# A change to a kernel

A Trainium2 kernel in Tile for eight cores. Each change is traced through the code before it is run; then its result is given, and at the end why.

## The inputs

From the reference program:

~~~python
D_MODEL = 1024
BATCH = 1
SEQ = 256
DEPTH = 2
CHUNK = 64
D_MIX = D_MODEL
D_POOL = D_MIX // 2
POOL_WINDOWS = (2, 4, 8, 16)
N_POOL_GROUPS = len(POOL_WINDOWS)
POOL_GROUP = D_POOL // N_POOL_GROUPS
D_MLSTM = D_MIX - D_POOL
N_MLSTM_HEADS = 4
MLSTM_HEAD_DIM = D_MLSTM // N_MLSTM_HEADS
CONV_WIDTH = 4
D_IN = D_POOL + 4 * D_MLSTM + 2 * N_MLSTM_HEADS
D_FF_DENSE = ((8 * D_MODEL // 3 + 127) // 128) * 128
N_EXPERTS = 8
TOP_K = 2
D_FF_EXPERT = 7 * D_MODEL // 2
N_DENSE_LAYERS = (DEPTH + 1) // 2
N_MOE_LAYERS = DEPTH // 2
ALPHA = (2 * DEPTH) ** 0.25
BETA = (8 * DEPTH) ** -0.25
LN_EPS = 1e-5
kernel_name = "hybrid_pool_mlstm_moe_deepnorm"
~~~

The reference program's inputs, by name, type and shape, before any split over the cores:

~~~text
x: bfloat16 [1, 256, 1024]
w_in: bfloat16 [2, 1024, 2568]
b_gates: bfloat16 [2, 8]
conv_w: bfloat16 [2, 4, 1024]
conv_b: bfloat16 [2, 1024]
pool_w: bfloat16 [2, 4, 128, 128]
pool_scale: bfloat16 [2, 512]
mlstm_g: bfloat16 [2, 512]
w_out: bfloat16 [2, 1024, 1024]
ln1_g: bfloat16 [2, 1024]
ln1_b: bfloat16 [2, 1024]
ln2_g: bfloat16 [2, 1024]
ln2_b: bfloat16 [2, 1024]
wg_dense: bfloat16 [1, 1024, 2816]
wu_dense: bfloat16 [1, 1024, 2816]
wd_dense: bfloat16 [1, 2816, 1024]
w_router: bfloat16 [1, 1024, 8]
b_router: bfloat16 [1, 8]
wg_exp: bfloat16 [1, 8, 1024, 3584]
wu_exp: bfloat16 [1, 8, 1024, 3584]
wd_exp: bfloat16 [1, 8, 3584, 1024]
~~~

## The kernel

This version passes the check below. Parts that the changes do not touch are left out, as marked.

~~~python
from concourse import mybir
import concourse.bass as bass
AF = mybir.ActivationFunctionType
ALU = mybir.AluOpType
AX = mybir.AxisListType
bf = mybir.dt.bfloat16
f32 = mybir.dt.float32
i32 = mybir.dt.int32
M8 = ("core_a", "core_b", "hbm")
ALPHA = 4.0 ** 0.25
EPS = 1e-5
LNEXP = "natural_log_exp_and_others"
GROUPS = [list(range(8))]
PUMPS = (0, 1, 14, 3, 21, 0, 5)
def input_shard_spec():
    return {
        "w_out": (None, None, M8),
        "wg_dense": (None, None, M8),
        "wu_dense": (None, None, M8),
        "wd_dense": (None, M8, None),
        "wg_exp": (None, None, None, "hbm"),
        "wu_exp": (None, None, None, "hbm"),
        "wd_exp": (None, None, "hbm", None),
    }
def kernel(tc, ins, outs):
    nc = tc.nc
    out = outs[0]
    V, S, G, T, SP = nc.vector, nc.scalar, nc.gpsimd, nc.tensor, nc.sync
    pid = nc.partition_id()
    hh = pid // 2
    pp = pid % 2
    NOSYNC = mybir.DependencyInfo(mybir.DependencyClass.NoSync, mybir.DependencyReason.DATA)
    SYNC = mybir.DependencyInfo(mybir.DependencyClass.Sync, mybir.DependencyReason.DATA)
    import contextlib
    es = contextlib.ExitStack()
    with es:
        cp = es.enter_context(tc.sbuf_pool(name="const", bufs=1))
        wp = es.enter_context(tc.sbuf_pool(name="wts", bufs=1))
        ap_ = es.enter_context(tc.sbuf_pool(name="act", bufs=1))
        tp = es.enter_context(tc.sbuf_pool(name="tmp", bufs=1))
        def ctile(shape, dt, name):
            return cp.tile(shape, dt, name=name)
        def act4(shape, dt, name):
            return ap_.tile(shape, dt, name=name, tag="act4", bufs=5)
        def tmp(shape, dt, name, tag=None, bufs=1):
            return tp.tile(shape, dt, name=name, tag=tag or name, bufs=bufs)
        queue, later, gates, free = [], [], [], []
        def load(dst, src, eng=SP):
            i = eng.dma_start(out=dst, in_=src)
            depth = 6 if len(queue) < 9 or free else 4
            if len(queue) >= depth:
                tc.add_manual_dep(i.ins, queue[-depth].ins.name, SYNC, reason="throttle")
            for g in gates:
                tc.add_manual_dep(i.ins, g.ins.name, SYNC, reason="exchange first")
            gates.clear()
            queue.append(i)
            return i
        def pump(n, gate=None):
            for _ in range(min(n, len(later))):
                load(*later.pop(0)())
            if gate is not None:
                gates.append(gate)
        x = ins["x"]
        xtok = act4([128, 2, 1024], bf, "xtok")
        for b in range(2):
            load(xtok[:, b], x[0, b * 128:(b + 1) * 128, :], (SP, S)[b])
        gw = ctile([128, 2, 8, 8], bf, "gw")
        def load_gw(l):
            load(gw[:, l], ins["w_in"][l].rearrange("(k p) f -> p k f", p=128)[:, :, 2560:2568])
        E0 = wp.tile([128, 8, 512], bf, name="E0", tag="s0")
        E1 = wp.tile([128, 8, 512], bf, name="E1", tag="s1")
        E2 = wp.tile([128, 4, 8, 128], bf, name="E2", tag="e2")
        def win(l, col):
            return ins["w_in"][l].rearrange("(k p) f -> p k f", p=128)[:, :, bass.ds(hh * 128 + col, 128)]
        def load_win(l, E):
            load(E[:, :, 0:128], win(l, 512))
            load(E[:, :, 128:256], win(l, 1024))
            load_gw(l)
            load(E[:, :, 256:384], win(l, 1536))
            load(E2[:, l], win(l, 0))
            load(E[:, :, 384:512], win(l, 2048))
        load_win(0, E0)
        def load_wout(l):
            load(E2[:, 2 + l], ins["w_out"][l].rearrange("(k p) f -> p k f", p=128))
        load_wout(0)
        parC = ctile([96, 128], bf, "parC")
        parL = ctile([64, 128], bf, "parL")
        bgraw = ctile([128, 16], bf, "bgraw")
        pw = ctile([128, 2, 128], bf, "pw")
        S.dma_start(out=parC[0:64], in_=ins["conv_w"][:, :, :].rearrange("l j (c p) -> (l j c) p", p=128))
        S.dma_start(out=parC[64:80], in_=ins["conv_b"][:, :].rearrange("l (c p) -> (l c) p", p=128))
        S.dma_start(out=parC[80:88], in_=ins["pool_scale"][:, :].rearrange("l (c p) -> (l c) p", p=128))
        S.dma_start(out=parC[88:96], in_=ins["mlstm_g"][:, :].rearrange("l (c p) -> (l c) p", p=128))
        S.dma_start(out=bgraw[:], in_=ins["b_gates"][:, :].flatten().partition_broadcast(128))
# ... lines 95 to 97 left out
        def bank(shape, dt, name):
            return pA.tile(shape, dt, name=name, tag="b", bufs=7)
        def warm(n, t=None):
            if n:
                t = t if t is not None else pA.tile([128, 512], f32, name="wm", tag="f", bufs=1)
                for _ in range(n):
                    T.matmul(t[:], zerob[:, 0:128], zerob[:], start=True, stop=True)
# ... lines 105 to 111 left out
        dif = ctile([128, 384], f32, "dif")
        iota = ctile([128, 256], f32, "iota")
        iotab = ctile([128, 256], bf, "iotab")
        tri = ctile([128, 128], f32, "tri")
        trisb = ctile([128, 128], bf, "trisb")
        xd = tmp([128, 2, 128], f32, "xd", "scr", 2)
        maskp = ctile([128, 2, 128], f32, "maskp")
        w4 = ctile([128, 4], f32, "w4")
        wcol = ctile([128, 1], f32, "wcol")
        xT = act4([128, 8, 256], bf, "xT")
        par = ctile([128, 160], f32, "par")
        hsel = ctile([128, 24], f32, "hsel")
# ... lines 124 to 127 left out
        hgb = ctile([128, 8], f32, "hgb")
        cw = lambda l, j, qk: hsel[:, l * 8 + j * 2 + qk: l * 8 + j * 2 + qk + 1]
        pcol = lambda i, l, k: par[:, i * 16 + l * 8 + k: i * 16 + l * 8 + k + 1]
        def sel_gates(l, V=V):
            V.tensor_copy(gsel[:, l].rearrange("p k (t o) -> p k t o", o=1), gw[:, l].rearrange("p k (t c) -> p k t c", c=4)[:, :, :, bass.ds(hh, 1)])
        def make_diag(l, V=V):
            for qk in range(2):
                for j in range(4):
                    V.tensor_scalar(diag[:, l, qk, j], identb[:], cw(l, j, qk), None, ALU.mult)
        ET = mybir.EngineType
        with tc.manual_schedule(engines={ET.PE, ET.DVE, ET.Pool}):
            V.memset(ident[:], 1.0)
            V.memset(zerob[:], 0.0)
            warm(6)
            G.affine_select(out=ident[:], in_=ident[:], pattern=[[1, 128]], compare_op=ALU.is_equal, fill=0.0, base=0, channel_multiplier=-1)
            G.iota(dif[:], pattern=[[1, 384]], base=-128, channel_multiplier=-1, allow_small_or_imprecise_dtypes=True)
            G.iota(iota[:], pattern=[[1, 256]], base=0, channel_multiplier=0, allow_small_or_imprecise_dtypes=True)
            for i, nm in enumerate(("ln1_g", "ln1_b", "ln2_g", "ln2_b")):
                G.dma_start(out=parL[i * 16:(i + 1) * 16], in_=ins[nm][:, :].rearrange("l (c p) -> (l c) p", p=128))
            for l in range(2):
                G.dma_start(out=pw[:, l], in_=ins["pool_w"][l, bass.ds(hh, 1)].rearrange("o c d -> (o c) d"))
            V.memset(ones[:], 1.0)
            V.memset(onesb[:], 1.0)
# ... lines 151 to 153 left out
            V.tensor_copy(identb[:], ident[:])
            V.tensor_scalar(tri[:], dif[:, 128:256], 0.0, None, ALU.is_ge)
            for i in range(2):
                V.tensor_copy(xd[:, i], dif[:, bass.ds(pp * 128 + (1 - i) * 128, 128)])
            V.tensor_scalar(maskp[:], xd[:], 0.0, -1e30, ALU.is_lt, ALU.mult)
            V.memset(zeros[:], 0.0)
            V.tensor_copy(wcol[:], w4[:, bass.ds(hh, 1)])
            for b in range(2):
                pt = bank([128, 8, 128], bf, "ptx")
                for k in range(8):
                    T.transpose(pt[:, k], xtok[:, b, k * 128:(k + 1) * 128], identb[:])
                V.tensor_copy(xT[:, 0:5, b * 128:(b + 1) * 128], pt[:, 0:5])
                S.copy(xT[:, 5:8, b * 128:(b + 1) * 128], pt[:, 5:8])
            sel_gates(0)
            psP = bank([128, 96], bf, "psPar")
            T.transpose(psP[:], parC[:], identb[0:96, 0:96])
            V.tensor_copy(par[:, 64:160], psP[:])
            V.tensor_copy(hsel[:].rearrange("p (m o) -> p m o", o=1), par[:, 64:160].rearrange("p (m c) -> p m c", c=4)[:, :, bass.ds(hh, 1)])
            make_diag(0)
            V.tensor_scalar(ncb[:], hsel[:, 16:20], -1.0, None, ALU.mult)
            V.tensor_copy(bgsel[:].rearrange("p (m o) -> p m o", o=1), bgraw[:].rearrange("p (m c) -> p m c", c=4)[:, :, bass.ds(hh, 1)])
        S.preload_act_table_set(LNEXP)
        cnt = tmp([128, 128], f32, "cnt", "hnm")
        V.tensor_scalar(cnt[:], iota[:, bass.ds(pp * 128, 128)], 1.0, wcol[:, 0:1], ALU.add, ALU.min)
        rcn = tmp([128, 128], f32, "rcn", "so")
        V.reciprocal(rcn[:], cnt[:])
        bt = tmp([128, 2, 128], f32, "bt", "scr", 2)
        V.tensor_scalar(bt[:], xd[:], wcol[:, 0:1], None, ALU.is_lt)
        V.scalar_tensor_tensor(bt[:], xd[:], 0.0, bt[:], ALU.is_ge, ALU.mult)
        for i in range(2):
            V.tensor_tensor(out=bt[:, i], in0=bt[:, i], in1=rcn[:], op=ALU.mult)
        V.tensor_scalar(xd[:], xd[:], 0.0, None, ALU.is_equal)
        band = ctile([128, 2, 128], bf, "band")
        V.tensor_tensor(out=band[:], in0=bt[:], in1=xd[:], op=ALU.subtract)
        def seq_mm(items):
            n = len(items)
            for i, (o, l, r, st) in enumerate(items):
                T.matmul(o, l, r, start=st, stop=i == n - 1, skip_group_check=True)
        stc = ctile([128, 2, 2, 33], bf, "stc")
        G.memset(stc[:], 0.0)
        def exchange(rs, rb, nm, cc, sems, dst, S4):
            rq = tmp([128, 256], bf, "rq" + nm, "rqb")
            S.activation(rq[:], rb[:], AF.Square)
            warm(2)
            p4 = bank([128, 4], f32, "p4" + nm)
            for b in range(2):
                for z, t in enumerate((rb, rq)):
                    T.matmul(p4[:, b * 2 + z:b * 2 + z + 1], t[:, b * 128:(b + 1) * 128], onesb[:, 0:1], start=b == 0 and z == 0, stop=b == 1 and z == 1, skip_group_check=True)
            s4 = tmp([128, 4], f32, "s4" + nm)
            s4i = V.tensor_copy(s4[:], p4[:])
            pump(0, s4i)
            cc.remote_dma_broadcast_einops(dst[:], rs[:], remote_sem=sems[0], repeat="R p t -> S p R t")
            cc.remote_dma_broadcast_einops(S4[:], s4[:], remote_sem=sems[1], repeat="R p t -> S p R t")
            cc.wait_inc(sems[0], 16, acquire=[dst[:]])
            cc.wait_inc(sems[1], 16, acquire=[S4[:]])
        def open_block(outs_, n):
            blk = contextlib.ExitStack()
            cc = blk.enter_context(tc.collective(replica_groups=GROUPS, shared_outs=[o[:] for o in outs_], sems=n))
            return blk, cc
        def stats(S4, zi, nm):
            tot = tmp([128, 4], f32, "tot" + nm)
# ... lines 215 to 217 left out
            V.scalar_tensor_tensor(var[:], t4[:, :, 0], 1.0 / 1024, t4[:, :, 0], ALU.mult, ALU.mult)
            V.tensor_tensor(out=var[:], in0=t4[:, :, 1], in1=var[:], op=ALU.subtract)
            V.tensor_scalar(var[:], var[:], 1.0 / 1024, 0.0, ALU.mult, ALU.max)
            V.tensor_scalar(stc[:, zi, :, 0], t4[:, :, 0], -1.0 / 1024, None, ALU.mult)
# ... lines 222 to 226 left out
            for b in range(2):
                T.matmul(prs_[:, b * 128:(b + 1) * 128], rcol[:, b:b + 1].to_broadcast([128, 128]), ident[:], start=b == 0, stop=b == 1, skip_group_check=True)
            pst_ = bank([33, 256], bf, "pst" + nm)
            for b in range(2):
                T.transpose(pst_[:, b * 128:(b + 1) * 128], stc[:, zi, b], identb[:])
            rstd = tmp([128, 256], f32, "rstd" + nm, "rstd")
            V.tensor_copy(rstd[:], prs_[:])
            st = tmp([33, 256], bf, "st" + nm, "st")
            S.copy(st[:], pst_[:])
            mr = tmp([128, 2], f32, "mr" + nm)
            V.scalar_tensor_tensor(mr[:], t4[:, :, 0], 1.0 / 1024, rcol[:], ALU.mult, ALU.mult)
            return rstd, rcol, st, mr, lastexp
        class After:
            def __init__(self, eng, inst):
                self.eng, self.inst = eng, inst
            def __getattr__(self, name):
                def issue(*a, **k):
                    i = getattr(self.eng, name)(*a, **k)
                    tc.add_manual_dep(i.ins, self.inst.ins.name, NOSYNC, reason="order")
                    return i
                return issue
        def gbcols(i, l, nm, V=V):
            t = tmp([128, 8, 33], bf, "gb" + nm, "gb")
            V.memset(t[:], 0.0)
            for z in range(2):
                V.tensor_copy(t[:, :, 32 * z:32 * z + 1], par[:, (i + z) * 16 + l * 8:(i + z) * 16 + l * 8 + 8].rearrange("p (k o) -> p k o", o=1))
            return t
        def fold(W, n, gb, sc, col, V=V):
            pf = pA.tile([33, 512], f32, name="pf", tag="f", bufs=1)
            for k in range(8):
                T.matmul(pf[:, 0:n], gb[:, k], W[:, k], start=k == 0, stop=k == 7)
            V.tensor_copy(sc[:, col:col + n], pf[:, 0:n])
        def own_norm(rown, rstd, mr, i, l, nm):
            pmr = bank([128, 256], f32, "pmr" + nm)
            for b in range(2):
                T.matmul(pmr[:, b * 128:(b + 1) * 128], mr[:, b:b + 1].to_broadcast([128, 128]), ident[:], start=b == 0, stop=b == 1, skip_group_check=True)
            h = tmp([128, 256], f32, "hown" + nm, "hown", 1)
            V.tensor_tensor(out=h[:], in0=rown[:], in1=rstd[:], op=ALU.mult)
            V.tensor_tensor(out=h[:], in0=h[:], in1=pmr[:], op=ALU.subtract)
            V.tensor_scalar(h[:], h[:], hgb[:, i * 2 + l: i * 2 + l + 1], hgb[:, (i + 1) * 2 + l:(i + 1) * 2 + l + 1], ALU.mult, ALU.add)
            return h
        def mixer(l, XT, E, ln, fill, mid=None, gap=None, pumps=(0, 0)):
            U = E2[:, l]
# ... lines 270 to 273 left out
            psO = bank([128, 128], f32, "psO")
            tk = lambda b: slice(b * 128, (b + 1) * 128)
            main = {"g": [], "q": [], "v": [], "u": [], "o": []}
            for b in range(2):
                for k in range(8):
                    main["g"].append((psG[:, b], XT[:, k, tk(b)], gs[:, k], b == 0 and k == 0))
            for z in range(2):
                for k in range(8):
                    main["q"].append((psQ[:, z], E[:, k, tk(z)], XT[:, k], z == 0 and k == 0))
            for b in range(2):
                for k in range(8):
                    main["v"].append((psV[:, b], XT[:, k, tk(b)], E[:, k, 256:384], b == 0 and k == 0))
            for b in range(2):
                for k in range(8):
                    main["u"].append((psV[:, 2 + b], XT[:, k, tk(b)], U[:, k], False))
            for k in range(8):
                main["o"].append((psO[:], XT[:, k, bass.ds(pp * 128, 128)], E[:, k, 384:512], k == 0))
            def run(items):
                for (o, a, r, s0) in items:
                    T.matmul(o, a, r, start=s0, stop=False, skip_group_check=True)
            fin = lambda o, a, r: T.matmul(o, a, r, start=False, stop=True, skip_group_check=True)
            if ln is None:
                run(main["g"]); run(main["q"])
                rcol = rco = None
            else:
                S4, zi, nm_, sc = ln
                seq = main["g"] + main["q"]
                run(seq[:28])
                rstd, rcol, st, mr_, _ = stats(S4, zi, nm_)
                run(seq[28:])
                for b in range(2):
                    fin(psG[:, b], st[:, tk(b)], sc[:, 640:642])
                for z in range(2):
                    fin(psQ[:, z], sc[:, tk(z)], st[:])
                rco = tmp([128, 1], f32, "rco")
                V.tensor_copy(rco[:], rcol[:, bass.ds(pp, 1)])
                nrco = tmp([128, 1], f32, "nrco")
                V.tensor_scalar(nrco[:], rco[:], -1.0, None, ALU.mult)
                sto = tmp([33, 128], bf, "sto")
                V.tensor_copy(sto[:], st[:, bass.ds(pp * 128, 128)])
            run(main["v"][:8])
            zp = tmp([128, 2, 260], bf, "zp")
            G.memset(zp[:, :, 0:4], 0.0)
            gat = tmp([128, 2, 2], f32, "gat")
# ... lines 318 to 328 left out
            e = tmp([128, 2], f32, "ge")
            V.scalar_tensor_tensor(e[:], gat[:, :, 1], -1.0, gat[:, :, 1], ALU.mult, ALU.min)
            S.activation(e[:], e[:], AF.Exp)
            S.activation(e[:], e[:], AF.Ln, bias=1.0)
            lf = tmp([128, 2], f32, "lf")
            V.scalar_tensor_tensor(lf[:], gat[:, :, 1], 0.0, e[:], ALU.min, ALU.subtract)
            psC = bank([128, 2, 256], f32, "psC")
            for z in range(2):
                for j in range(4):
                    T.matmul(psC[:, z], diag[:, l, z, j], zp[:, z, j + 1:j + 257], start=z == 0 and j == 0, stop=z == 1 and j == 3, skip_group_check=True)
            psB = bank([128, 2], f32, "psB")
            T.matmul(psB[:, 0:1], tri[:], lf[:, 0:1], start=True, stop=False, skip_group_check=True)
            T.matmul(psB[:, 1:2], tri[:], lf[:, 1:2], start=False, stop=False, skip_group_check=True)
            T.matmul(psB[:, 1:2], ones[:], lf[:, 0:1], start=False, stop=True, skip_group_check=True)
            bcol = tmp([128, 2], f32, "bcol")
            V.tensor_copy(bcol[:], psB[:])
            acol = tmp([128, 2], f32, "acol")
            V.tensor_tensor(out=acol[:], in0=gat[:, :, 0], in1=bcol[:], op=ALU.subtract)
            own = bass.ds(pp * 128, 128)
            sg = tmp([128, 384], f32, "sg")
            S.activation(sg[:, 256:384], psC[:, 0, own], AF.Exp, scale=-1.0, bias=ncb[:, 2 * l:2 * l + 1])
            S.activation(sg[:, 0:256], psC[:, 1], AF.Exp, scale=-1.0, bias=ncb[:, 2 * l + 1:2 * l + 2])
            S.activation(sg[:], sg[:], AF.Ln, bias=1.0)
            S.activation(sg[:], sg[:], AF.Exp, scale=-1.0)
            run(main["v"][8:])
            psR = bank([128, 256], f32, "psR")
            for b in range(2):
                T.matmul(psR[:, tk(b)], acol[:, b:b + 1].to_broadcast([128, 128]), ident[:], start=b == 0, stop=b == 1, skip_group_check=True)
            if ln is not None:
                for b in range(2):
                    fin(psV[:, b], st[:, tk(b)], sc[:, 256:384])
            va = tmp([128, 2, 132], bf, "va")
            G.memset(va[:, :, 128:132], 1.0)
# ... lines 362 to 366 left out
            kq = tmp([128, 384], bf, "kq")
            cb = lambda z: hsel[:, 16 + 2 * l + z:17 + 2 * l + z]
            kqi = V.scalar_tensor_tensor(kq[:, 256:384], psC[:, 0, own], cb(0), sg[:, 256:384], ALU.add, ALU.mult)
            mrep = tmp([128, 256], f32, "mrep")
            sci_ = V.tensor_tensor_scan(mrep[:], psR[:], zeros[:], 0.0, ALU.max, ALU.max)
            tc.add_manual_dep(sci_.ins, kqi.ins.name, NOSYNC, reason="order")
            mown = mrep[:, own]
            nm = tmp([128, 2, 128], f32, "nm")
            V.tensor_tensor(out=nm[:], in0=maskp[:], in1=mown.unsqueeze(1).to_broadcast([128, 2, 128]), op=ALU.subtract)
            V.scalar_tensor_tensor(kq[:, 0:256], psC[:, 1], cb(1), sg[:, 0:256], ALU.add, ALU.mult)
            ew = tmp([128, 2, 128], f32, "ew")
# ... lines 378 to 380 left out
            V.tensor_copy(mrow[:], mrep[0:1, own])
            run(main["o"])
            run(main["u"])
            if ln is not None:
                fin(psO[:], sto[:], sc[:, 384:512])
                for b in range(2):
                    fin(psV[:, 2 + b], st[:, tk(b)], sc[:, 512:640])
            psS = bank([128, 2, 128], f32, "psS")
            for i in range(2):
                T.matmul(psS[:, i], kq[:, tk(i)], kq[:, 256:384], start=i == 0, stop=i == 1, skip_group_check=True)
            wt = tmp([128, 2, 128], bf, "wt")
            V.scalar_tensor_tensor(wt[:], psS[:], 128.0 ** -0.5, ew[:], ALU.mult, ALU.mult)
            psM = bank([128, 1], f32, "psMc")
            T.matmul(psM[:], mrow[:], ones[0:1, 0:1], start=True, stop=True)
            em = tmp([128, 1], f32, "em")
            V.tensor_tensor(out=em[:], in0=psM[:], in1=bcol[:, bass.ds(pp, 1)], op=ALU.add)
            V.tensor_scalar(em[:], em[:], -40.0, None, ALU.max)
            S.activation(em[:], em[:], AF.Exp, scale=-2.0)
# ... lines 399 to 402 left out
            ut = tmp([128, 2, 128], bf, "ut")
            so = tmp([128, 128], f32, "so")
            if ln is None:
                i_ = S.activation(so[:], psO[:], AF.Exp, scale=-1.0)
            else:
                i_ = S.activation(so[:], psO[:], AF.Exp, scale=nrco[:, 0:1])
            tc.add_manual_dep(i_.ins, lastew.ins.name, NOSYNC, reason="order")
            S.activation(so[:], so[:], AF.Ln, bias=1.0)
            S.activation(so[:], so[:], AF.Exp, scale=-1.0)
            for b in range(2):
                if ln is None:
# ... lines 414 to 416 left out
                tc.add_manual_dep(i_.ins, lastew.ins.name, NOSYNC, reason="order")
# ... lines 418 to 420 left out
            for i in range(2):
                T.matmul(psD[:], ut[:, i], band[:, i], start=i == 0, stop=i == 1)
            dT = tmp([128, 128], bf, "dT")
            S.copy(dT[:], psD[:])
# ... lines 425 to 440 left out
            S.activation(dn[:], dn[:], AF.Exp, scale=-0.5)
            hn = tmp([128, 128], f32, "hnm")
            V.scalar_tensor_tensor(hn[:], psN[:, 0:128], mv[:, 0:1], so[:], ALU.subtract, ALU.mult)
            yb = tmp([128, 128], bf, "yb")
            V.tensor_scalar(yb[:], hn[:], dn[:, 0:1], None, ALU.mult)
            blks.append(opener())
            psY = bank([128, 128], bf, "psY")
            T.transpose(psY[:], yb[:], identb[:])
            ysl = V.tensor_scalar(ys[:, 1], psY[:], hsel[:, 22 + l:23 + l], None, ALU.mult)
            pump(pumps[0], ysl)
            blk, cc = blks.pop()
            yg = ygs[l]
            cc.remote_dma_broadcast_einops(yg[:], ys[:], remote_sem=cc.sems[0], repeat="R p j t -> S p R j t")
            cc.wait_inc(cc.sems[0], 16, acquire=[yg[:]])
            pump(pumps[1])
            fv = fill() if ln is None else fill(rstd, mr_)
            pX = bank([128, 256], f32, "pX")
            n = 0
            for j in range(2):
                for h in range(4):
                    T.matmul(pX[:].rearrange("p (a t) -> p a t", a=2), E2[:, 2 + l, j * 4 + h], yg[:, 2 * h:2 * h + 2, j], start=n == 0, stop=n == 7)
                    n += 1
            return blk, cc, pX, ((rstd, mr_, fv) if ln is not None else fv)
        xown = tmp([128, 256], f32, "xown")
        xg = tmp([128, 256], f32, "xg")
        V.tensor_copy(xown[:].rearrange("p (o t) -> p o t", o=1), xT[:, bass.ds(pid, 1), :])
        WG = wp.tile([128, 8, 352], bf, name="WG", tag="s2")
        WU = wp.tile([128, 8, 352], bf, name="WU", tag="s3")
        WD = wp.tile([128, 3, 1024], bf, name="WD", tag="s4")
        for z in range(4):
            load(WG[:, 2 * z:2 * z + 2], ins["wg_dense"][0].rearrange("(k p) f -> p k f", p=128)[:, 2 * z:2 * z + 2])
        for z in range(4):
            load(WU[:, 2 * z:2 * z + 2], ins["wu_dense"][0].rearrange("(k p) f -> p k f", p=128)[:, 2 * z:2 * z + 2])
        for z in range(3):
            n = 128 if z < 2 else 96
            load(WD[0:n, z], ins["wd_dense"][0, z * 128:z * 128 + n, :])
        load_gw(1)
        wr = ctile([128, 8, 8], bf, "wr")
        brow = ctile([128, 8], bf, "brow")
        lnrep = ctile([128, 4, 256], bf, "lnrep")
        gwr = ctile([128, 2, 8, 8], f32, "gwr")
        gws = ctile([128, 2, 8], f32, "gws")
        nse = ctile([128, 8], f32, "nse")
        ce = ctile([128, 8], f32, "ce")
        gwo = ctile([128, 9], bf, "gwo")
        gwf = ctile([128, 8], f32, "gwf")
        gwl = ctile([128, 8], bf, "gwl")
        def later_win(l, E):
            for dst, col in ((E[:, :, 0:128], 512), (E[:, :, 128:256], 1024), (E[:, :, 256:384], 1536), (E2[:, l], 0), (E[:, :, 384:512], 2048)):
                later.append(lambda dst=dst, col=col: (dst, win(l, col)))
            later.append(lambda: (E2[:, 2 + l], ins["w_out"][l].rearrange("(k p) f -> p k f", p=128)))
        later_win(1, E1)
        GUW, DW, slot_of = {}, {}, {}
        slots = ["x%d" % i for i in range(10)] + ["s2", "s3", "s4", "s0", "s1", "e2"] + ["x%d" % i for i in range(5)]
        def slot(shape, name):
            if name not in slot_of:
                slot_of[name] = wp.tile(shape, bf, name=name, tag=slots[len(slot_of)])
            return slot_of[name]
        def load_gu(j, z, kh):
            GUW[j] = slot([128, 2, 8, 256], "gu_%d" % j)
            x_, c = j // 7, j % 7
            src = ins[("wg_exp", "wu_exp")[z]][0, bass.ds(hh + 4 * x_, 1), kh * 512:(kh + 1) * 512, c * 256:(c + 1) * 256]
            return GUW[j][:, z, kh * 4:(kh + 1) * 4], src.rearrange("o (k p) f -> p (o k) f", p=128)
        def load_d(j, f):
            h = (j % 2) * 2
            DW[j] = slot([128, 4, 1024], "d_%d" % (j // 2))[:, h:h + 2]
            x_, r = j // 7, (j % 7) * 256 + f * 128
            src = ins["wd_exp"][0, bass.ds(hh + 4 * x_, 1), r:r + 128, :]
            return DW[j][:, f], src.rearrange("o p d -> (o p) d")
        for j in range(14):
            for z in range(2):
                for kh in range(2):
                    later.append(lambda j=j, z=z, kh=kh: load_gu(j, z, kh))
            for f in range(2):
                later.append(lambda j=j, f=f: load_d(j, f))
        SP.dma_start(out=wr[:], in_=ins["w_router"][0].rearrange("(k p) e -> p k e", p=128))
        SP.dma_start(out=brow[:], in_=ins["b_router"][0, :].partition_broadcast(128))
        scf = tmp([33, 704], bf, "scf", "sc")
        gbs = []
        def mid0():
            psL = bank([128, 64], bf, "psL")
            T.transpose(psL[:], parL[:], identb[0:64, 0:64])
            V.tensor_copy(par[:, 0:64], psL[:])
            gbs.append(gbcols(0, 0, "10"))
        def fill0():
            V.tensor_copy(hgb[:].rearrange("p (m o) -> p m o", o=1), par[:, 0:64].rearrange("p (m c) -> p m c", c=8)[:, :, bass.ds(pid, 1)])
            V.tensor_scalar(xg[:], xown[:], ALPHA, hgb[:, 0:1], ALU.mult, ALU.mult)
            fold(WU, 352, gbs[0], scf, 352)
        ygs, blks = {}, []
        ygs[0] = act4([128, 8, 2, 128], bf, "yg0")
        R0 = act4([128, 8, 256], bf, "R0")
        S40 = tmp([128, 8, 4], f32, "S40")
        opener = lambda: open_block([ygs[0], R0, S40], 3)
        blk, cc, pX0, _ = mixer(0, xT, E0, None, fill0, mid0, lambda: fold(WG, 352, gbs[0], scf, 0), pumps=PUMPS[0:2])
        r0 = tmp([128, 256], f32, "r0", "rown", 2)
        rs = tmp([128, 256], bf, "rs0", "rs")
        V.scalar_tensor_tensor(rs[:], pX0[:], hgb[:, 0:1], xg[:], ALU.mult, ALU.add)
        rb = tmp([128, 256], bf, "rb0", "rb")
        V.scalar_tensor_tensor(rb[:], xown[:], ALPHA, pX0[:], ALU.mult, ALU.add)
        r0i = V.scalar_tensor_tensor(r0[:], xown[:], ALPHA, pX0[:], ALU.mult, ALU.add)
        exchange(rs, rb, "0", cc, cc.sems[1:], R0, S40)
        blk.close()
        pump(PUMPS[2])
        def router_params(V):
            for z in range(2):
                V.tensor_tensor(out=gwr[:, z], in0=wr[:], in1=par[:, z * 16 + 8:z * 16 + 16].unsqueeze(2).to_broadcast([128, 8, 8]), op=ALU.mult)
                V.tensor_reduce(gws[:, z], gwr[:, z].rearrange("p k e -> p e k"), axis=AX.X, op=ALU.add)
            pse = bank([128, 2, 8], f32, "pse")
            T.matmul(pse[:].rearrange("p z e -> p (z e)"), ones[:], gws[:].rearrange("p z e -> p (z e)"), start=True, stop=True)
            V.tensor_scalar(nse[:], pse[:, 0], -1.0, None, ALU.mult)
            V.tensor_tensor(out=ce[:], in0=pse[:, 1], in1=brow[:], op=ALU.add)
            V.memset(gwo[:], 1.0)
            V.tensor_copy(gwf[:].rearrange("p (o e) -> p o e", o=1), gwr[:, 0, bass.ds(pid, 1), :])
            V.tensor_copy(gwo[:, 0:8], gwf[:])
            V.tensor_tensor(out=gwl[:], in0=gwf[:], in1=gwo[:, 0:8], op=ALU.subtract)
        warm(4)
        Vl = After(V, r0i)
        sel_gates(1, Vl)
        gb20 = gbcols(2, 0, "20", Vl)
        router_params(Vl)
        make_diag(1, Vl)
        warm(2)
        Vl.tensor_copy(iotab[:], iota[:])
        Vl.tensor_scalar(trisb[:], dif[:, 128:256], 0.0, None, ALU.is_gt)
        FT = [(0, 128), (128, 128), (256, 96)]
        pg = []
        for j, (f0, n) in enumerate(FT):
            p = bank([128, 2, 256], f32, "pg%d" % j)
            pg.append(p)
            for z, W in enumerate((WG, WU)):
                for k in range(8):
                    T.matmul(p[0:n, z], W[:, k, f0:f0 + n], R0[:, k], start=z == 0 and k == 0, stop=False, skip_group_check=True)
            if j == 1:
                rstd0, _, st0, mr0, lexp = stats(S40, 0, "0")
                pre = S.preload_act_table_set("silu_and_others")
                tc.add_manual_dep(pre.ins, lexp.ins.name, NOSYNC, reason="table")
        for j, (f0, n) in enumerate(FT):
            for z in range(2):
                T.matmul(pg[j][0:n, z], scf[:, z * 352 + f0:z * 352 + f0 + n], st0[:], start=False, stop=z == 1, skip_group_check=True)
        at = tmp([128, 3, 256], bf, "at")
        lastsilu = None
        sci = tmp([33, 642], bf, "sci", "sc")
        pfs = bank([33, 130], f32, "pfs")
        for k in range(8):
            T.matmul(pfs[:, 0:128], gb20[:, k], E2[:, 1, k], start=k == 0, stop=False, skip_group_check=True)
        for k in range(8):
            T.matmul(pfs[:, 128:130], gb20[:, k], gsel[:, 1, k], start=False, stop=k == 7, skip_group_check=True)
        for j, (f0, n) in enumerate(FT):
            g = tmp([128, 256], f32, "fg", bufs=2)
            V.tensor_tensor(out=g[0:n], in0=pg[j][0:n, 0], in1=rstd0[0:n], op=ALU.mult)
            gs_ = tmp([128, 256], bf, "gsl", bufs=3)
            lastsilu = S.activation(gs_[0:n], g[0:n], AF.Silu)
            u_ = tmp([128, 256], bf, "gup", bufs=2)
# ... lines 594 to 596 left out
        tc.add_manual_dep(pre.ins, lastsilu.ins.name, NOSYNC, reason="table")
        After(S, pre).copy(sci[:, 512:642], pfs[:])
        pf = [bank([128, 2, 256], f32, "pfd%d" % i) for i in range(4)]
        for j, (f0, n) in enumerate(FT):
            for d in range(8):
                T.matmul(pf[d // 2][:, d % 2], WD[0:n, j, d * 128:(d + 1) * 128], at[0:n, j], start=j == 0 and d % 2 == 0, stop=j == 2 and d % 2 == 1, skip_group_check=True)
        h0 = own_norm(r0, rstd0, mr0, 0, 0, "0")
        hg0 = tmp([128, 256], f32, "hg0", "xg")
# ... lines 605 to 608 left out
        pump(0, fsl)
        pump(PUMPS[3])
        fr = act4([128, 8, 256], bf, "fr")
        R2 = act4([128, 8, 256], bf, "R2")
        S42 = tmp([128, 8, 4], f32, "S42")
        blk, cc = open_block([fr, R2, S42], 3)
        cc.remote_dma_broadcast_einops(fr[:], fs[:], remote_sem=cc.sems[0], rearrange="R p S t -> S p R t")
        cc.wait_inc(cc.sems[0], 16, acquire=[fr[:]])
        fold(E1, 512, gb20, sci, 0)
        pa = bank([128, 256], f32, "pa")
        for r in range(8):
# ... lines 620 to 625 left out
        r2i = V.scalar_tensor_tensor(r2[:], h0[:], ALPHA, pa[:], ALU.mult, ALU.add)
        exchange(rs2, rb2, "2", cc, cc.sems[1:], R2, S42)
        blk.close()
        pump(PUMPS[4])
        warm(3)
        def fill1(rs_, m_):
            h = own_norm(r2, rs_, m_, 2, 0, "2")
            warm(4)
            return h
        ygs[1] = act4([128, 8, 2, 128], bf, "yg1")
        RT = act4([128, 8, 148], f32, "RT")
        opener = lambda: open_block([ygs[1], RT], 2)
        blk, cc, pX1, (_, _, x1) = mixer(1, R2, E1, (S42, 1, "2", sci), fill1, None, lambda: warm(5), pumps=PUMPS[5:7])
        selT = ctile([128, 2, 32], bf, "selT")
        selB = ctile([128, 2, 32], bf, "selB")
# ... lines 641 to 643 left out
        for b in range(2):
            V.tensor_scalar(selT[:, b], dif[:, bass.ds(pid * 32 + 128 - 128 * b, 32)], 0.0, None, ALU.is_equal)
            V.tensor_copy(selB[:, b, b * 16:(b + 1) * 16], s16[:])
        gm = ctile([128, 128], f32, "gm")
# ... lines 648 to 655 left out
        rl1 = tmp([128, 256], bf, "rl1", "rs")
        V.tensor_tensor(out=rl1[:], in0=r1[:], in1=rb1[:], op=ALU.subtract)
        r1q = tmp([128, 256], bf, "r1q", "rqb")
        S.activation(r1q[:], rb1[:], AF.Square)
# ... lines 660 to 663 left out
        for b in range(2):
            bs = slice(b * 128, (b + 1) * 128)
            T.matmul(pl[:, b, 0:9], rb1[:, bs], gwo[:], start=b == 0, stop=False, skip_group_check=True)
            T.matmul(pl[:, b, 0:8], rb1[:, bs], gwl[:], start=False, stop=False, skip_group_check=True)
            T.matmul(pl[:, b, 9:10], r1q[:, bs], onesb[:, 0:1], start=False, stop=False, skip_group_check=True)
            T.matmul(pl[:, b, 0:9], rl1[:, bs], gwo[:], start=False, stop=b == 1, skip_group_check=True)
        rt = tmp([128, 148], f32, "rt")
        S.copy(rt[:, 0:128].bitcast(bf), ptk[:].rearrange("p b d -> p (b d)"))
        rtl = V.tensor_copy(rt[:, 128:148], pl[:].rearrange("p b s -> p (b s)"))
        pump(0, rtl)
        cc.remote_dma_broadcast_einops(RT[:], rt[:], remote_sem=cc.sems[1], repeat="R p f -> S p R f")
        cc.wait_inc(cc.sems[1], 16, acquire=[RT[:]])
        blk.close()
        free.append(True)
        pump(len(later))
        for i, nm in enumerate(("ln1_g", "ln1_b", "ln2_g", "ln2_b")):
            SP.dma_start(out=lnrep[:, i], in_=ins[nm][1].rearrange("(q f) -> q f", q=4).unsqueeze(1).to_broadcast([4, 32, 256]))
        ps.close()
        pB = es.enter_context(tc.psum_pool(name="psB", bufs=1, reuse_waits="tile"))
        gu = [pB.tile([128, 2, 256], f32, name="gu%d" % i) for i in range(4)]
        yq = [pB.tile([128, 512], f32, name="yq%d" % i) for i in range(4)]
# ... lines 685 to 691 left out
        V.tensor_tensor(out=vr[:], in0=mu[:], in1=mu[:], op=ALU.mult)
        V.scalar_tensor_tensor(vr[:], tot[:, :, 9], 1.0 / 1024, vr[:], ALU.mult, ALU.subtract)
        V.tensor_scalar(vr[:], vr[:], 0.0, None, ALU.max)
        S.activation(vr[:], vr[:], AF.Ln, bias=epsc[:, 0:1])
# ... lines 696 to 708 left out
        lo = tmp([128, 2, 2], f32, "lo")
        V.tensor_copy(lo[:].rearrange("p b (x o) -> p b x o", o=1), lg[:].rearrange("p b (x c) -> p b x c", c=4)[:, :, :, bass.ds(hh, 1)])
        sel = tmp([128, 2, 2], f32, "sel")
        V.tensor_tensor(out=sel[:], in0=lo[:], in1=mx[:, :, 1:2].to_broadcast([128, 2, 2]), op=ALU.is_ge)
        selb = tmp([128, 2, 2], bf, "selb")
        V.tensor_copy(selb[:], sel[:])
        psp = yq[1]
        mm = lambda o, a, r, st, sp: T.matmul(o, a, r, start=st, stop=sp, skip_group_check=True)
        mm(psp[:, 0:2], trisb[:], selb[:, 0], True, False)
        mm(psp[:, 2:4], trisb[:], selb[:, 1], False, False)
# ... lines 719 to 727 left out
        for x_ in range(2):
            for b in range(2):
                V.tensor_scalar(PB[:, x_, b], iotab[:], pos[:, b * 2 + x_:b * 2 + x_ + 1], sel[:, b, x_:x_ + 1], ALU.is_equal, ALU.mult)
        NR, WR = {}, {}
        counts = {}
        def count_registers(x_, engines):
            for e, eng in engines:
                rg = eng.value_load(cnts[0:1, x_:x_ + 1], min_val=1, max_val=256)
                counts[e, x_] = rg
                NR[e, x_] = eng.shape_register(x_)
                eng.move_shape([NR[e, x_]], [[(1, rg)]])
        def busy(n, t):
            for _ in range(n):
                T.matmul(t[:], zerob[:, 0:128], zerob[:], start=True, stop=True)
        busy(4, yq[2])
        count_registers(0, (("t", T),))
        def wide_registers(x_, engines, reg, n):
            for e, eng in engines:
                WR[e, x_] = eng.shape_register(reg)
                rg = (counts[e, x_] - 1) // 128 * (n - 1) + 1
                eng.move_shape([WR[e, x_]], [[(1, rg)]])
# ... lines 749 to 751 left out
        V.tensor_tensor(out=dl[:], in0=lo[:], in1=mx[:, :, 0:1].to_broadcast([128, 2, 2]), op=ALU.subtract)
        S.activation(cwt[:], dl[:], AF.Exp)
        V.tensor_tensor(out=d2[:], in0=mx[:, :, 1], in1=mx[:, :, 0], op=ALU.subtract)
        lexp1 = S.activation(d2[:], d2[:], AF.Exp)
        pre = S.preload_act_table_set("silu_and_others")
        tc.add_manual_dep(pre.ins, lexp1.ins.name, NOSYNC, reason="table")
        heT = [act4([128, 8, 256], bf, "heT%d" % x_) for x_ in range(2)]
        first_evacs = []
        def gather(x_, k2s):
            tn, vn, sn = NR["t", x_], NR.get(("v", x_)), NR.get(("s", x_))
            for k2 in k2s:
# ... lines 763 to 767 left out
                for z in range(2):
# ... lines 769 to 771 left out
                    elif x_ == 0:
                        i_ = S.activation(heT[x_][:, k], pgt[:, z], AF.Identity, scale=pcol(0, 1, k), bias=pcol(1, 1, k))
                        tc.add_manual_dep(i_.ins, pre.ins.name, NOSYNC, reason="order")
# ... lines 775 to 779 left out
        def next_gu():
            rot[0] += 1
            return gu[(rot[0] - 1) % 4]
# ... lines 783 to 787 left out
        def residual():
            prs = yq[1]
            for dq in range(4):
                for b in range(2):
                    T.matmul(prs[dq * 32:(dq + 1) * 32, 0:256], selT[:, b], hT_tok[:, b, dq * 256:(dq + 1) * 256], start=b == 0, stop=b == 1, skip_group_check=True)
            V.tensor_tensor(out=hres[:], in0=prs[:, 0:256], in1=lnrep[:, 0], op=ALU.mult)
            V.tensor_tensor(out=hres[:], in0=hres[:], in1=lnrep[:, 1], op=ALU.add)
            V.tensor_scalar(hres[:], hres[:], ALPHA, None, ALU.mult)
        yTs, yb = [], []
        def result_tiles():
            x_ = len(yb)
            yTs.append(act4([128, 8, 256], bf, "yT_%d" % x_))
            G.memset(yTs[x_][:], 0.0)
            yb.append(act4([128, 2, 1024], bf, "yb_%d" % x_))
            G.memset(yb[x_][:, 1], 0.0)
        PT = tmp([128, 2, 2, 256], bf, "PT")
# ... lines 804 to 853 left out
        def scatter(q, x_):
            b, dh = q // 2, q % 2
            if q not in sbank:
                sbank[q] = next_gu()[:].rearrange("p a t -> p (a t)")
            pv, tw = sbank[q], WR["t", x_]
            T.matmul(pv, PT[:, x_, 0, b * 128:(b + 1) * 128], yb[x_][:, 0, dh * 512:(dh + 1) * 512], start=x_ == 0, stop=False, skip_group_check=True)
            T.matmul(pv.shape_from_register(tw), PT[:, x_, 1, b * 128:(b + 1) * 128], yb[x_][:, 1, dh * 512:(dh + 1) * 512].shape_from_register(tw), start=False, stop=x_ == 1, skip_group_check=True)
        os_ = [wp.tile([128, 2, 512], bf, name="os%d" % i, tag="x%d" % (5 + i)) for i in range(2)]
        orv = [wp.tile([128, 2, 512], bf, name="orv%d" % i, tag="x%d" % (8 + i)) for i in range(2)]
        oe = wp.tile([128, 8, 256], bf, name="oe", tag="x7")
# ... lines 864 to 908 left out
        tc.add_manual_dep(pre.ins, lastsilu.ins.name, NOSYNC, reason="table")
# ... lines 910 to 915 left out
        for dh in range(2):
            cc.wait_inc(cc.sems[dh], 16, acquire=[orv[dh][:]])
        residual()
        busy(5, yq[2])
# ... lines 920 to 924 left out
        st = tmp([128, 2], f32, "stf")
# ... lines 926 to 938 left out
        of = tmp([128, 256], bf, "of")
        V.scalar_tensor_tensor(of[:], rf[:], vf[:, 0:1], lnrep[:, 3], ALU.mult, ALU.add)
        cc.remote_dma_broadcast_einops(oe[:], of[:], remote_sem=cc.sems[2], repeat="R p f -> S p R f")
        cc.wait_inc(cc.sems[2], 16, acquire=[oe[:]])
        blk.close()
        for dq in range(4):
# ... lines 945 to 947 left out
~~~

## The check

Each version is built for the chip and then run in the instruction-level simulator with its race detector on. The run must end, and the outputs must be finite and agree with the reference within bounds. A version can fail by a data race, a semaphore race, a deadlock, NaN or inf, wrong values, a read of memory that it has not written, or a refusal by the build. The simulator fills memory that was never written with NaN and refuses most reads of bytes that still belong to an earlier tile. Tile gives a tile its slot at its first write; tiles of one tag take their slots in the order in which the code first writes them, while other ready work may be reordered; a deadlock over slots is found when the kernel is built.

## Change 1, to the kernel above

~~~diff
--- before.py
+++ after.py
@@ -45,8 +45,8 @@
         def tmp(shape, dt, name, tag=None, bufs=1):
             return tp.tile(shape, dt, name=name, tag=tag or name, bufs=bufs)
         queue, later, gates, free = [], [], [], []
-        def load(dst, src, eng=SP):
-            i = eng.dma_start(out=dst, in_=src)
+        def load(dst, src):
+            i = SP.dma_start(out=dst, in_=src)
             depth = 6 if len(queue) < 9 or free else 4
             if len(queue) >= depth:
                 tc.add_manual_dep(i.ins, queue[-depth].ins.name, SYNC, reason="throttle")
@@ -63,7 +63,7 @@
         x = ins["x"]
         xtok = act4([128, 2, 1024], bf, "xtok")
         for b in range(2):
-            load(xtok[:, b], x[0, b * 128:(b + 1) * 128, :], (SP, S)[b])
+            load(xtok[:, b], x[0, b * 128:(b + 1) * 128, :])
         gw = ctile([128, 2, 8, 8], bf, "gw")
         def load_gw(l):
             load(gw[:, l], ins["w_in"][l].rearrange("(k p) f -> p k f", p=128)[:, :, 2560:2568])
@@ -173,22 +173,19 @@
             V.tensor_scalar(ncb[:], hsel[:, 16:20], -1.0, None, ALU.mult)
             V.tensor_copy(bgsel[:].rearrange("p (m o) -> p m o", o=1), bgraw[:].rearrange("p (m c) -> p m c", c=4)[:, :, bass.ds(hh, 1)])
         S.preload_act_table_set(LNEXP)
-        cnt = tmp([128, 128], f32, "cnt", "hnm")
-        V.tensor_scalar(cnt[:], iota[:, bass.ds(pp * 128, 128)], 1.0, wcol[:, 0:1], ALU.add, ALU.min)
-        rcn = tmp([128, 128], f32, "rcn", "so")
-        V.reciprocal(rcn[:], cnt[:])
-        bt = tmp([128, 2, 128], f32, "bt", "scr", 2)
-        V.tensor_scalar(bt[:], xd[:], wcol[:, 0:1], None, ALU.is_lt)
-        V.scalar_tensor_tensor(bt[:], xd[:], 0.0, bt[:], ALU.is_ge, ALU.mult)
-        for i in range(2):
-            V.tensor_tensor(out=bt[:, i], in0=bt[:, i], in1=rcn[:], op=ALU.mult)
-        V.tensor_scalar(xd[:], xd[:], 0.0, None, ALU.is_equal)
         band = ctile([128, 2, 128], bf, "band")
-        V.tensor_tensor(out=band[:], in0=bt[:], in1=xd[:], op=ALU.subtract)
-        def seq_mm(items):
-            n = len(items)
-            for i, (o, l, r, st) in enumerate(items):
-                T.matmul(o, l, r, start=st, stop=i == n - 1, skip_group_check=True)
+        def make_band():
+            cnt = tmp([128, 128], f32, "cnt", "gsl", 3)
+            V.tensor_scalar(cnt[:], iota[:, bass.ds(pp * 128, 128)], 1.0, wcol[:, 0:1], ALU.add, ALU.min)
+            rcn = tmp([128, 128], f32, "rcn", "gsl", 3)
+            V.reciprocal(rcn[:], cnt[:])
+            bt = tmp([128, 2, 128], f32, "bt", "scr", 2)
+            V.tensor_scalar(bt[:], xd[:], wcol[:, 0:1], None, ALU.is_lt)
+            V.scalar_tensor_tensor(bt[:], xd[:], 0.0, bt[:], ALU.is_ge, ALU.mult)
+            for i in range(2):
+                V.tensor_tensor(out=bt[:, i], in0=bt[:, i], in1=rcn[:], op=ALU.mult)
+            V.tensor_scalar(xd[:], xd[:], 0.0, None, ALU.is_equal)
+            V.tensor_tensor(out=band[:], in0=bt[:], in1=xd[:], op=ALU.subtract)
         stc = ctile([128, 2, 2, 33], bf, "stc")
         G.memset(stc[:], 0.0)
         def exchange(rs, rb, nm, cc, sems, dst, S4):
@@ -293,7 +290,7 @@
                     T.matmul(o, a, r, start=s0, stop=False, skip_group_check=True)
             fin = lambda o, a, r: T.matmul(o, a, r, start=False, stop=True, skip_group_check=True)
             if ln is None:
-                run(main["g"]); run(main["q"])
+                run(main["q"]); run(main["g"])
                 rcol = rco = None
             else:
                 S4, zi, nm_, sc = ln
@@ -463,7 +460,6 @@
             return blk, cc, pX, ((rstd, mr_, fv) if ln is not None else fv)
         xown = tmp([128, 256], f32, "xown")
         xg = tmp([128, 256], f32, "xg")
-        V.tensor_copy(xown[:].rearrange("p (o t) -> p o t", o=1), xT[:, bass.ds(pid, 1), :])
         WG = wp.tile([128, 8, 352], bf, name="WG", tag="s2")
         WU = wp.tile([128, 8, 352], bf, name="WU", tag="s3")
         WD = wp.tile([128, 3, 1024], bf, name="WD", tag="s4")
@@ -518,6 +514,8 @@
         scf = tmp([33, 704], bf, "scf", "sc")
         gbs = []
         def mid0():
+            make_band()
+            V.tensor_copy(xown[:].rearrange("p (o t) -> p o t", o=1), xT[:, bass.ds(pid, 1), :])
             psL = bank([128, 64], bf, "psL")
             T.transpose(psL[:], parL[:], identb[0:64, 0:64])
             V.tensor_copy(par[:, 0:64], psL[:])
@@ -525,13 +523,13 @@
         def fill0():
             V.tensor_copy(hgb[:].rearrange("p (m o) -> p m o", o=1), par[:, 0:64].rearrange("p (m c) -> p m c", c=8)[:, :, bass.ds(pid, 1)])
             V.tensor_scalar(xg[:], xown[:], ALPHA, hgb[:, 0:1], ALU.mult, ALU.mult)
-            fold(WU, 352, gbs[0], scf, 352)
+            fold(WU, 352, gbs[0], scf, 352, V)
         ygs, blks = {}, []
         ygs[0] = act4([128, 8, 2, 128], bf, "yg0")
         R0 = act4([128, 8, 256], bf, "R0")
         S40 = tmp([128, 8, 4], f32, "S40")
         opener = lambda: open_block([ygs[0], R0, S40], 3)
-        blk, cc, pX0, _ = mixer(0, xT, E0, None, fill0, mid0, lambda: fold(WG, 352, gbs[0], scf, 0), pumps=PUMPS[0:2])
+        blk, cc, pX0, _ = mixer(0, xT, E0, None, fill0, mid0, pumps=PUMPS[0:2])
         r0 = tmp([128, 256], f32, "r0", "rown", 2)
         rs = tmp([128, 256], bf, "rs0", "rs")
         V.scalar_tensor_tensor(rs[:], pX0[:], hgb[:, 0:1], xg[:], ALU.mult, ALU.add)
@@ -553,8 +551,9 @@
             V.tensor_copy(gwf[:].rearrange("p (o e) -> p o e", o=1), gwr[:, 0, bass.ds(pid, 1), :])
             V.tensor_copy(gwo[:, 0:8], gwf[:])
             V.tensor_tensor(out=gwl[:], in0=gwf[:], in1=gwo[:, 0:8], op=ALU.subtract)
-        warm(4)
         Vl = After(V, r0i)
+        fold(WG, 352, gbs[0], scf, 0, Vl)
+        warm(2)
         sel_gates(1, Vl)
         gb20 = gbcols(2, 0, "20", Vl)
         router_params(Vl)
~~~

### Trace

1. The hunks, in order.
 - `load` loses `eng`; every load issues from SP.
 - The second `xtok` half moves from ACT to SP.
 - The band arithmetic moves into `make_band()`. `cnt` and `rcn` go from tags `hnm` and `so` to `gsl` with 3 bufs, `bt` keeps `scr` with 2, and `band` stays a const tile. `seq_mm` is removed.
 - In the mixer without `ln`, `run(main["q"])` comes before `run(main["g"])` (psQ, psG).
 - The copy `xT` → `xown` leaves the top level.
 - `mid0` gains `make_band()` and that copy.
 - `fill0` passes `V` to `fold`.
 - The first mixer call no longer passes `gap`.
 - `warm(4)` is replaced by `fold(WG, 352, gbs[0], scf, 0, Vl)` and `warm(2)` after the first exchange.

2. SP loads. The printed calls are `load(dst, src)`, and `pump` does `load(*later.pop(0)())`. Every printed lambda in `later` returns a pair, so the two-argument form fits. The throttle, unchanged, uses depth 6 while `len(queue) < 9`: entries 0 to 5 are free and entry 6 depends on entry 0. Both x halves are entries 0 and 1 as before, and each dependency points back to an earlier load, so there is no cycle. The Trainium skill says issuing engines share the same 16 DMA engines, and that a dependent access must wait on completion; the reader `T.transpose(pt[:, k], xtok[:, b, ...])` is a tracked read of the tile, so its wait follows whichever queue carries the load. The halves are disjoint.

3. Does `band` still have a writer before its reader? The reader is `T.matmul(psD[:], ut[:, i], band[:, i], ...)`. The writer now runs where the mixer calls `mid`, and that line is among the omitted ones. What the print fixes: `mid` is a mixer parameter, the old `gap` used `gbs[0]`, which only `mid0` fills, so `mid` ran before `gap`, and `fill0` used `par[:, 0:64]` afterwards. This puts `mid` before `gap` but does not by itself put it before psD. If the call stood in the omitted stretch after `S.copy(dT[:], psD[:])`, `band` would be read unwritten. Earlier omitted stretches (318–328, 362–366, 399–402) are equally open. This remains the main unseen line.

4. Inside `make_band`. `cnt` is 128 × 4 = 512 bytes per partition, as is `gs_` at 256 × 2, so the `gsl` slots do not grow. First writes of the tag in order begin with cnt, rcn, then three `gs_`. With three slots, gs_ 0 takes the third; gs_ 1 and gs_ 2 can take the slots of cnt and rcn once these are released. The last read of cnt is `V.reciprocal`, and the last of rcn is the `V.tensor_tensor` into `bt`; both stand in the first mixer, far ahead of the Silu loop. `bufs=3` matches the later `tmp(..., "gsl", bufs=3)`.

5. Could `scr` deadlock? `xd` takes slot one and is now held until `make_band` ends; `bt` takes slot two. Two other `scr` tiles first written between `maskp` and `mid` and live together would make the second wait on `xd`. No printed tile in that stretch carries the tag. The printed operand sources are alive: `iota`, `wcol` and `band` are const tiles, `xd` is written in the manual block, and `tri` and `maskp` have their own tiles. All operands are SBUF on VectorE starting at partition 0, so no pair of inputs begins in different quadrants.

6. Is `hnm` or `so` harmed? `hn` is `[128, 128]` f32 on `hnm` and `so` is the same size on its own tag; each now simply loses an earlier occupant. No wait depended on that occupant.

7. The order q, then g. psQ is `[128, z, 256]` f32 by its uses, filling 2 × 256 × 4 = 2048 bytes, one whole bank, so psG cannot share it. First trips: psQ[:,0] k=0 starts with True; z=1 k=0 starts with False, and since the start cleared the bank's bits, it overwrites its own columns. psG: b=0 k=0 True, b=1 k=0 False in the same way. Each group keeps its own start, so swapping does not change sums. Slots of tag `b`: the two first writes swap, with the same number live. Both tiles have the same later consumers (gat, zp), and PE runs both groups before psV's first matmul, so no new wait closes a circle.

8. `xown`. Readers: `xg` in `fill0`, then `rb` and `r0`. All are coded after the mixer's `mid` call, since `fill0` already needed `par[:, 0:64]`, written there. `xT` sits in `act4` with five slots: xtok, xT, yg0, R0, fs fill them, and fr is sixth. The copy reads `xT` before its last matmul readers are all coded or shortly after, well before any slot recycling. The dynamic index `bass.ds(pid, 1)` is over 8 blocks, pid 0 to 7.

9. Does dropping `gap` call `None`? The call is in an omitted line. The signature has `gap=None` beside `mid=None`, and the second mixer already passes `mid` as None, so that one is guarded; for `gap` the default is consistent with a guard, though unseen. `seq_mm` has no printed caller either.

10. The moved fold. Its eight matmuls read `gbs[0]` (tag `gb`, one buf) and `WG`. Next in code is `gb20 = gbcols(2, 0, "20", Vl)`, whose memset needs the `gb` slot. The fold's reads precede it in code and depend on nothing after, so the slot is released. Here the slot does not circle.

11. `scf`. First write is now columns 352 to 703 by `fill0`, then 0 to 351 by the moved fold. Readers `scf[:, z * 352 + f0: ...]` span 0 to 703 and stand after both. Sharing tag `sc`, `sci` is first written later still. `fold` accepts `V`, and `Vl.tensor_copy` goes through `After.__getattr__`, adding a NOSYNC edge to `r0i`, an earlier VectorE instruction, so it points backward.

12. PSUM tag `f`, one buf. In order: fill0's `pf`, exchange's `wm` from `warm(2)`, the moved `pf`, then `wm`. Each is released by a VectorE copy or by its own matmuls. The copy waits for `r0i`, which needs pX0, and pX0's matmuls precede on PE. No cycle arises. The copy reads PSUM into bf16 SBUF with one PSUM input, which is legal.

13. Weighing. Slots, banks, operand legality and write order close on printed lines. The riskiest new access is the psD read of `band`; what bounds it is `mid0` being called ahead of its dependent uses in the mixer, with the exact line unseen. The guard for `gap` is second. A pass is forecast; if not, an unwritten `band` or a refused build is the likely form.

Verdict before the run: it passes the check (chance of passing: 82 in 100).

### Result

The version passed the check.

## Why change 1 passed

A near version deadlocked:

~~~text
concourse.bass_interp.DeadlockException: Deadlock detected!
Tile rcn_428 (needed by I-429, InstReciprocal from kernel.py::181) is waiting for a slot of tag 'so' of pool 'tmp' (bufs=1); all of that tag's slots are held by so_420.
Tile hnm_465 (needed by I-466, InstTensorScalarPtr from kernel.py::440) is waiting for a slot of tag 'hnm' (without tag= or offset=, a tile's tag is its name) of pool 'tmp' (bufs=1); all of that tag's slots are held by cnt_426.
If the tiles on a line above must be live at the same time, raise bufs= for their tag or give some of them another tag.
[cut]
~~~

From that version to this one:

~~~diff
--- before.py
+++ after.py
@@ -176,7 +176,7 @@
         band = ctile([128, 2, 128], bf, "band")
         def make_band():
-            cnt = tmp([128, 128], f32, "cnt", "hnm")
+            cnt = tmp([128, 128], f32, "cnt", "gsl", 3)
             V.tensor_scalar(cnt[:], iota[:, bass.ds(pp * 128, 128)], 1.0, wcol[:, 0:1], ALU.add, ALU.min)
-            rcn = tmp([128, 128], f32, "rcn", "so")
+            rcn = tmp([128, 128], f32, "rcn", "gsl", 3)
             V.reciprocal(rcn[:], cnt[:])
             bt = tmp([128, 2, 128], f32, "bt", "scr", 2)
~~~

The change could most easily break on tmp slots. `make_band` now runs inside the mixer, where `so` and `hn` also live, and the tags `so` and `hnm` have `bufs=1`. The near version kept `cnt` on `hnm` and `rcn` on `so`.

Its message shows a closed circle. `rcn_428`, written by I-429, waits for `so`, held by so_420. That slot is freed only after `V.scalar_tensor_tensor(hn[:], psN[:, 0:128], mv[:, 0:1], so[:], ...)` reads `so`. That write (the message's I-466) waits for `hnm`, held by cnt_426. `cnt` is freed only after `V.reciprocal(rcn[:], cnt[:])`, which is I-429.

Here `cnt = tmp([128, 128], f32, "cnt", "gsl", 3)` and the matching `rcn` line take two of three 512-byte slots. The tag's next users are the three `gs_` tiles of the Silu loop, first written after the mixer, when both slots can be released. `so` and `hnm` then have no tenant from the band code.

In the passing kernel the band code stood ahead of the mixer, so `cnt` and `rcn` took their slots first and could be released without waiting for `so` or `hn`. The rule, slots in first-write order and held until the last reader, rests on the statement of Tile under the check, on Tile releasing a tile only after all its accessors, and on the message.

On a chip. No chip run of this version is shown, and a pass in the simulator leaves that open.

The trace in hindsight. The forecast was right. Step 4 decided it: `gsl` holds `cnt` and `rcn`, and the `gs_` tiles come later. The circle through `so` and `hnm` was not seen.

Step 6 is false: "No wait depended on that occupant." Both tags have one slot, so in the old kernel `so` had to wait for `rcn`, and `hn` for `cnt`.

Steps 3, 9 and 13 rested on left-out lines. The message puts `cnt` and `rcn` after the first write of `so`, which rules out the three stretches step 3 lists as open. The pass settles that `band` is written before psD reads it and that a missing `gap` is accepted. Together they leave lines 414 to 416 and 418 to 420 for the call, which step 3 does not name.

To carry over. When code with temporaries is moved into a function that runs later, check each temporary's single-slot tag against the tiles live there: two tiles that each hold the slot the other chain needs make a circle.
